# A change to a kernel

A Trainium2 kernel in raw Bass. Each change is traced through the code before it is run; then its result is given, and at the end why.

## The inputs

From the reference program:

~~~python
D_MODEL = 1024
BATCH = 1
SEQ = 512
DEPTH = 1
CHUNK = 64
D_MIX = D_MODEL
D_POOL = D_MIX // 2
D_LRU = D_MIX - D_POOL
POOL_WINDOWS = (2, 4, 8, 16)
POOL_GROUPS = len(POOL_WINDOWS)
POOL_GW = D_POOL // POOL_GROUPS
LRU_HEADS = 8
LRU_HD = D_LRU // LRU_HEADS
CONV_W = 4
LRU_C = 8.0
PEER_HEADS = 8
PEER_NKEYS = 128
PEER_N = PEER_NKEYS * PEER_NKEYS
PEER_DKEY = 256
PEER_TOPK = 16
PEER_BLOCK = 128
LN_EPS = 1e-5
ALPHA = (2.0 * DEPTH) ** 0.25
BETA = (8.0 * DEPTH) ** -0.25
kernel_name = "hybrid_pool_rglru_peer_deepnorm_adaln"
_drawn_inputs = setup_inputs
def setup_inputs(seed: int = 0) -> dict:
    key = jax.random.key(seed)
    ks = jax.random.split(key, 32)
    f32 = jnp.float32
    D = D_MODEL
    L = DEPTH
    def nrm(k, shape, s):
        return jax.random.normal(k, shape, f32) * s
    gate_slots = jnp.repeat(jnp.array([0.0, 0.0, 1.0, 0.0, 0.0, 1.0], f32), D)
    a_c = jax.random.uniform(ks[15], (L, D_LRU), f32, 0.9, 0.999)
    a0 = a_c ** (1.0 / LRU_C)
    return {
        "x": nrm(ks[0], (BATCH, SEQ, D), 1.0),
        "c": nrm(ks[1], (BATCH, D), 1.0),
        "ln0_g": 1.0 + nrm(ks[2], (D,), 0.02),
        "ln0_b": nrm(ks[3], (D,), 0.02),
        "ada_w": nrm(ks[4], (L, D, 6 * D), 0.2 * D ** -0.5),
        "ada_b": gate_slots + nrm(ks[5], (L, 6 * D), 0.02),
        "w_in": nrm(ks[6], (L, D, D_POOL + 2 * D_LRU), D ** -0.5),
        "pool_w": nrm(ks[7], (L, POOL_GROUPS, POOL_GW, POOL_GW), POOL_GW ** -0.5),
        "pool_scale": 1.0 + nrm(ks[8], (L, D_POOL), 0.02),
        "conv_w": nrm(ks[9], (L, CONV_W, 1, D_LRU), CONV_W ** -0.5),
        "conv_b": nrm(ks[10], (L, D_LRU), 0.02),
        "lru_wa": nrm(ks[11], (L, LRU_HEADS, LRU_HD, LRU_HD), LRU_HD ** -0.5),
        "lru_ba": nrm(ks[12], (L, LRU_HEADS, LRU_HD), 0.02),
        "lru_wx": nrm(ks[13], (L, LRU_HEADS, LRU_HD, LRU_HD), LRU_HD ** -0.5),
        "lru_bx": nrm(ks[14], (L, LRU_HEADS, LRU_HD), 0.02),
        "lru_lambda": jnp.log(a0) - jnp.log1p(-a0),
        "w_out": nrm(ks[16], (L, D_MIX, D), BETA * D_MIX ** -0.5),
        "ln1_g": 1.0 + nrm(ks[17], (L, D), 0.02),
        "ln1_b": nrm(ks[18], (L, D), 0.02),
        "peer_wq": nrm(ks[19], (L, D, PEER_HEADS * PEER_DKEY), D ** -0.5),
        "peer_k1": nrm(ks[20], (L, PEER_NKEYS, PEER_DKEY // 2), (PEER_DKEY // 2) ** -0.5),
        "peer_k2": nrm(ks[21], (L, PEER_NKEYS, PEER_DKEY // 2), (PEER_DKEY // 2) ** -0.5),
        "peer_u": nrm(ks[22], (L, PEER_N, D), D ** -0.5),
        "peer_v": nrm(ks[23], (L, PEER_N, D), BETA),
        "ln2_g": 1.0 + nrm(ks[24], (L, D), 0.02),
        "ln2_b": nrm(ks[25], (L, D), 0.02),
    }
def setup_inputs(seed=0):
    import zlib
    import numpy as np
    out = dict(_drawn_inputs(seed))
    spreads = {}
    factors = {'lru_ba': 19.445, 'lru_bx': 5.725, 'ln2_g': 8.167, 'ln2_b': 8.021, 'pool_scale': 2.791}
    for name, (base, spread) in spreads.items():
        noise = np.random.default_rng([zlib.crc32(name.encode()), seed]).standard_normal(out[name].shape)
        drawn = base * np.exp(spread * noise) if base else spread * noise
        out[name] = __import__('jax').numpy.asarray(drawn.astype(out[name].dtype))
    for name, factor in factors.items():
        out[name] = (out[name] * factor).astype(out[name].dtype)
    return out
~~~

## The kernel

This version passes the check below. Parts that the changes do not touch are left out, as marked.

~~~python
from contextlib import ExitStack
import concourse.bass as bass
from concourse import mybir
from concourse.alu_op_type import AluOpType as ALU
F32 = mybir.dt.float32
F32R = mybir.dt.float32r
F16 = mybir.dt.float16
U32 = mybir.dt.uint32
I32 = mybir.dt.int32
ACT = mybir.ActivationFunctionType
AX = mybir.AxisListType
P = 128
D = 1024
KD = D // P
S = 512
TB = S // P
DENSE = TB - 1
SD = DENSE * P
# ... lines 19 to 22 left out
CONV_W = 4
H = 8
DK = 256
NK = 128
K = 16
PICKS = H * K
CHUNK_C = 512
PIECES, SLOT_OF = zip(
# ... lines 31 to 40 left out
GATE_BANKS = {4: 6, 5: 5}
# ... lines 42 to 45 left out
ALPHA = 2.0 ** 0.25
LRU_C = 8.0
DROPPED = -3.0e38
PAD_P = max(WINDOWS)
PAD_C = 4
NT = NK
GT = 2
RT = 2 * GT
OUTS = 2 * DENSE
NGROUP = NT // GT
PER = 4
LOOPS = NGROUP // PER - 1
CLOSE = 2
# ... lines 59 to 61 left out
PICKS_AT = ((0, 0, 1, 1) + tuple(4 + c % 2 for c in range(PER, PER * AT_GELU))
            + tuple(4 + (c % 2 or c in (34, 46)) for c in range(PER * AT_GELU, PER * LOOPS)))
DH = D // 2
TOK = 2
PAIRS = 4
STEPS = DENSE * 2 * 4
# ... lines 68 to 71 left out
T_TURN, T_RANK, T_SCATTER, T_STORE = 35, 36, STEPS, 4
T_EARLY = T_RANK + T_SCATTER + T_STORE
GATE_UP = 2.0 ** 15
COLS = {}
_n = 0
for _name, _w in (("c", 8), ("ada_b", 48), ("ln0_g", 8), ("ln0_b", 8), ("ln1_g", 8), ("ln1_b", 8),
                  ("pool_scale", 4), ("conv_b", 4), ("lru_ba", 4), ("lru_bx", 4), ("lam", 4),
                  ("conv_w", 16)):
    COLS[_name] = (_n, _n + _w)
    _n += _w
NCOLS = _n
ROWS = ("ln0_g", "ln0_b", "ln1_g", "ln1_b", "ln2_g", "ln2_b", "gate1_b", "gate2_b")
FIN_PARTS = ((slice(0, D),),) * (DENSE - 1) + ((slice(0, D // 2), slice(D // 2, D)),) + ((slice(0, D),),)
BANKS_X = (2, 3, 4, 5, 6)
Z_LEAD = 4
BANKS_R = (4, 5, 6, 2, 4, 5, 6, 4)
NZ = 12
Z_BANKS = 4
Y_BANKS = 7
AT_NATURAL = 1
X_STORE = 5
STORE_PARTS = tuple(slice(a, a + NT // 8) for a in range(0, NT // 2, NT // 8))
PARTS = len(STORE_PARTS)
# ... lines 95 to 100 stand in the diff
C_ID, C_IOTA, C_ONE, C_MEAN, C_EPS, C_CNT = 0, P, 2 * P, 3 * P, 3 * P + 1, 3 * P + 2
NCONST = C_CNT + NG * PAD_P
class Chain:
    def __init__(self, eng, sem, reg=None, per=0):
        self.eng, self.sem, self.reg, self.per, self.n = eng, sem, reg, per, 0
    def link(self, ins):
        ins.then_inc(self.sem, 1)
        self.n += 1
        self.eng.wait_ge(self.sem, self.n if self.reg is None else self.reg * self.per + self.n)
def build(nc, x, cols, rows, consts, ada_w, w_in, w_out, wq, pool_w, wa, wx, k1t, k2t, ut, u, v, out):
    ctx = ExitStack()
    with ctx:
        def sb(name, shape, dt=F32):
            return ctx.enter_context(nc.sbuf_tensor(name, shape, dt))
        def sem(name):
            return ctx.enter_context(nc.semaphore(name))
        gates = nc.dram_tensor("gates_dram", [NT // 2, P, NST, 2 * STAGE_T], F32, kind="Internal").ap()
        x_dram = nc.dram_tensor("x_between_dram", [TB, P, D], F32, kind="Internal").ap()
        early = nc.dram_tensor("early_dram", [T_EARLY, P, SD], F32, kind="Internal").ap()
        bank = [ctx.enter_context(nc.psum_tensor(f"bank{i}", [P, 512], F32)) for i in range(8)]
        row_g = sb("row_g", [P, D])
        row_b = sb("row_b", [P, D])
        row_gate = sb("row_gate", [P, D])
        cst = sb("cst", [P, NCONST])
        col = sb("col", [P, NCOLS])
        mod = sb("mod", [P, 48])
        sc = sb("sc", [P, 96])
        st = sb("st", [P, TB, 2, 6])
        mv = sb("mv", [P, TB, 2])
        sd = sb("sd", [P, TB])
        rstd = sb("rstd", [P, TB])
        nmean = sb("nmean", [P, TB])
        h_hi = sb("h_hi", [P, KD, S], F32R)
        pick_at = sb("pick_at", [P, PICKS], I32)
        pick_w, dots, pick_g = (sb(n, [P, PICKS]) for n in ("pick_w", "dots", "pick_g"))
        before = ExitStack()
        ARENA = 23552
        wbuf = before.enter_context(nc.sbuf_tensor("wbuf", [P, SLOTS * KD * CHUNK_C], F32))
        arena = before.enter_context(nc.sbuf_tensor("arena", [P, ARENA], F32))
        xt = before.enter_context(nc.sbuf_tensor("xt", [P, TB, D], F32))
        ramp = before.enter_context(nc.sbuf_tensor("ramp", [P, NG, PAD_P], F32))
        hsum, hmean = (before.enter_context(nc.sbuf_tensor(n, [P, H, KD], F32)) for n in ("hsum", "hmean"))
        before.close()
        u_raw = sb("u_raw", [P, RT, KD, P])
        v_raw = sb("v_raw", [P, RT, D])
        first_rows = sb("first_rows", [P, 2, D])
        gate_in = sb("gate_in", [P, 2, NST, 2, STAGE_T])
        sb("gap0", [P, 512])
# ... lines 149 to 163 stand in the diff
        iota = cst[:, C_IOTA:C_IOTA + P]
        ones = cst[:, C_ONE:C_ONE + P]
        mean_col = cst[:, C_MEAN:C_MEAN + 1]
        eps = cst[:, C_EPS:C_EPS + 1]
        inv_count = cst[:, C_CNT:C_CNT + NG * PAD_P].rearrange("p (g w) -> p g w", g=NG)
        def vec(name, j=None):
            a, b = COLS[name]
            return col[:, a:b] if j is None else col[:, a + j:a + j + 1]
        silu_c = sc[:, 0:8]
        scale1, bias1, scale2, bias2 = (sc[:, 8 * n:8 * n + 8] for n in (1, 2, 3, 4))
        decay = sc[:, 40:44]
        ndecay = sc[:, 44:48]
        t4 = [sc[:, 48 + 4 * n:52 + 4 * n] for n in range(7)]
# ... lines 177 to 201 left out
        third = v_hi.rearrange("p r s d -> p (r s d)")[:, 0:2 * D].rearrange("p (w k n) -> p w k n", w=2, k=KD)
# ... lines 203 to 210 left out
        stage_b, tail = carve([(NT, STAGE_T), (5120,)])
        stage = [wbuf[:, KD * CHUNK_C:3 * KD * CHUNK_C].rearrange("p (a b) -> p a b", a=NT), stage_b]
# ... lines 213 to 224 left out
        x_back = u_raw.rearrange("p t k e -> p t (k e)")
# ... lines 226 to 228 left out
        def last_v(j):
            return tuple(t[:, 4 * j:4 * j + 4, :].rearrange("p (m k) n -> p m (k n)", m=2) for t in (h_hi, h_lo))
        def last_w(j):
            return tuple(t.rearrange("p g k e -> p (g k e)")[:, 2 * j * SD:2 * (j + 1) * SD]
                         .rearrange("p (m n) -> p m n", m=2) for t in (u_hi, u_lo))
        s_x = [sem(f"x_landed{n}") for n in range(TB)]
        s_piece = [sem(f"piece_landed{n}") for n in range(SLOTS)]
        s_u = [sem(f"u_landed{n}") for n in range(RT)]
        s_v = [sem(f"v_pair_landed{n}") for n in range(2)]
        s_g = [sem(f"gate_pair_landed{n}") for n in range(2)]
        s_early = [sem(f"early_landed{n}") for n in range(2)]
        s_spill = [sem(f"early_stored{n}") for n in range(GT)]
        s_cst, s_col, s_rows, s_gatew, s_keys, s_out = (
            sem(n) for n in ("cst_landed", "col_landed", "rows_landed", "gatew_landed", "keys_landed",
                             "out_stored"))
        s_stage = [sem(f"stage_stored{n}") for n in range(2)]
        s_last = [sem(f"last_gates_stored{n}") for n in range(PARTS)]
        s_grow = sem("late_gate_block_summed")
        s_late = [sem(f"late_ada_landed{n}") for n in range(2)]
        s_tap = sem("last_tap_ready")
        (s_zero, s_silu, s_modmm, s_sc, s_aggr, s_sd, s_ln, s_tr, s_hfull_v, s_hfull_a, s_zmm, s_zev, s_poolmm, s_pooly,
         s_poolev, s_conv, s_gmm, s_sig, s_absl, s_expl, s_decay, s_a, s_th, s_bsq, s_sqrt,
         s_lru, s_part, s_gatein, s_rowg, s_ymm, s_yres, s_x0mul, s_x0) = (
            sem(n) for n in (
# ... lines 253 to 258 left out
        (s_hmean, s_centre, s_qmm, s_qev, s_smm, s_sev, s_routed, s_e1e2, s_qsd,
         s_shift, s_exp, s_wt, s_hot, s_scmm, s_scev) = (
            sem(n) for n in (
# ... lines 262 to 265 left out
        s_hhi, s_hlo, s_uhi, s_ulo, s_vhi, s_vlo, s_whi, s_wlo, s_keyof = (
            sem(n) for n in ("h_hi_ready", "h_lo_ready", "u_hi_ready", "u_lo_ready", "v_hi_ready", "v_lo_ready",
                             "weighted_hi_ready", "weighted_lo_ready", "key_table_ready"))
        s_amm, s_act, s_w, s_vmm, s_acc, s_zacc, s_fsd, s_frs = (
            sem(n) for n in ("expert_summed", "expert_gelu", "expert_weighted", "value_summed", "value_added",
                             "picked_zeroed", "final_sd_ready", "final_times_gain"))
        s_fin = [sem(f"output{n}_ready") for n in range(TB)]
        s_wthi, s_wtlo = sem("weights_hi_ready"), sem("weights_lo_ready")
        s_onehot = sem("index_onehots_ready")
        s_first = sem("first_weights_landed")
        s_ulo_part = sem("first_chunks_of_low_input")
        s_half = [sem(f"first_half_of_piece_{j}_landed") for j in range(NSPLIT)]
        s_vg = sem("last_values_gated")
        s_nmean, s_ln0 = sem("mean_times_rstd"), sem("first_normalised")
        s_xs, s_xb, s_xl = sem("residual_stored"), sem("residual_back"), sem("last_residual_back")
        s_rows_of = [sem(f"picked_rows_landed{n}") for n in range(NBUF)]
        s_pick, s_used, s_hnmm, s_hnat, s_dotg, s_pickg = (
# ... lines 283 to 288 stand in the diff
                                                         "late_gate_step", "final_step", "final_stats"))
        src = {"ada": ada_w, "win": w_in, "wout": w_out, "wq": wq}
        at_piece = {p: n for n, p in enumerate(PIECES)}
        win_order = [j for name, j in PIECES if name == "win"]
        def piece(name, j):
            return piece_buf[:, SLOT_OF[at_piece[(name, j)]]]
        def wait_piece(eng, name, j):
            n = at_piece[(name, j)]
            eng.wait_ge(s_piece[SLOT_OF[n]], 16 * SLOT_OF[:n + 1].count(SLOT_OF[n]))
        def used_up(n):
            name, j = PIECES[n]
# ... lines 300 to 323 left out
        def _(sp):
            for tb in range(TB):
                sp.dma_start(xt[:, tb, :], x[tb * P:(tb + 1) * P, :]).then_inc(s_x[tb], 16)
            for n, (name, j) in enumerate(PIECES):
# ... lines 328 to 330 left out
                elif slot in SLOT_OF[:n]:
# ... lines 332 to 346 left out
            def store_early(i, c):
                tile = i * RT + c
                sp.wait_ge(s_act, i * RT + (c + 1))
# ... lines 350 to 392 left out
            for n in range(T_SCATTER):
# ... lines 394 to 400 left out
                if n == T_SCATTER - 2:
                    sp.wait_ge(s_stage[0], 16 * (PARTS * DENSE + 1))
# ... lines 403 to 427 left out
            def load_pair(i, c, late=True):
                if late:
                    load_u(i, T_EARLY + c)
                sp.wait_ge(s_vlo, i * PER + (c + 1))
                load_v(i, c + 2)
                sp.wait_ge(s_w, i * PER + (c + 1))
                load_gates(i, c + 2)
                sp.wait_ge(s_wlo, i * PER + (c + 1))
# ... lines 436 to 445 left out
            sp.wait_ge(s_ulo, NT)
            sp.dma_start(x_back[:, 0:DENSE, :], x_dram[0:DENSE].rearrange("t p d -> p t d")).then_inc(s_xb, 16)
            sp.wait_ge(s_fin[XB], 1)
            sp.dma_start(out[XB * P:(XB + 1) * P, :], x_last).then_inc(s_out, 16)
            for tb in range(DENSE):
                for n, part_of in enumerate(FIN_PARTS[tb]):
                    sp.wait_ge(s_fin[tb], n + 1)
                    sp.dma_start(out[tb * P:(tb + 1) * P, part_of], x_back[:, tb, part_of]).then_inc(s_out, 16)
            sp.wait_ge(s_out, 16 * sum(len(parts) for parts in FIN_PARTS))
        @block.gpsimd
        def _(pool):
            def load_rows(g, b, to=(row_g[:, :], row_b[:, :])):
                for row, name in zip(to, (g, b)):
                    r = ROWS.index(name)
                    pool.dma_start(row, rows[r:r + 1, :].to_broadcast([P, D])).then_inc(s_rows, 16)
            def load_gate_bias(name):
                r = ROWS.index(name)
                pool.dma_start(row_gate[:, :], rows[r:r + 1, :].to_broadcast([P, D])).then_inc(s_gatein, 16)
            for buf in (zp[:, :, 0:PAD_P], pa[:, :, 0:PAD_P], pb[:, :, 0:PAD_P], zx[:, :, 0:PAD_C], wab, wxb):
                pool.memset(buf, 0.0).then_inc(s_zero, 1)
            def affine(n):
                if n == 0:
                    pool.wait_ge(s_tr, 2 * KD)
                    pool.wait_ge(s_rows, 64)
                tb, cols_of = n // 2 % TB, slice(n % 2 * 512, n % 2 * 512 + 512)
                x_of = xt[:, tb, cols_of]
                if n < 2 * TB:
                    pool.tensor_tensor(x_of, x_of, row_g[:, cols_of], ALU.mult).then_inc(s_x0mul, 1)
                else:
                    pool.wait_ge(s_x0mul, n - 2 * TB + 1)
                    pool.tensor_tensor(x_of, x_of, row_b[:, cols_of], ALU.add).then_inc(s_x0, 1)
# ... lines 477 to 512 left out
            def split_u(i, c):
                pool.wait_ge(s_uhi, i * RT + (c + 1))
                for ks, done in ((slice(0, KD // 2), s_ulo_part), (slice(KD // 2, KD), s_ulo)):
# ... lines 516 to 532 left out
            def fetch(n):
                of, k = (u, v_rows)[n // PICKS], n % PICKS
                if n >= NBUF:
                    pool.wait_ge(s_used, n - NBUF + 1)
                pool.indirect_dma_start(row_buf(n), None, of, bass.IndirectOffsetOnAxis(ap=pick_at[:, k:k + 1], axis=0)
                                        ).then_inc(s_rows_of[n % NBUF], 16)
            v_rows = v.rearrange("t p d -> (t p) d")
            pool.wait_ge(s_pick, 1)
            pool.wait_ge(s_stage[0], 16 * (PARTS * DENSE + 1))
            pool.wait_ge(s_w, 1)
            for n in range(2):
                fetch(n)
            pool.wait_ge(s_part, 12)
            for n in range(2, 2 * PICKS):
                fetch(n)
            for o in range(OUTS):
                tb, cols_of = o // 2, slice(o % 2 * DH, (o % 2 + 1) * DH)
                pool.wait_ge(s_scaled, tb + 1)
# ... lines 551 to 556 stand in the diff
            act.dma_start(cst[:, :], consts).then_inc(s_cst, 16)
            act.wait_ge(s_col, 16)
            act.activation(silu_c, vec("c"), ACT.Silu).then_inc(s_silu, 1)
            act.wait_ge(s_absl, 1)
            act.activation(t4[2], t4[0], ACT.Exp, scale=-1.0).then_inc(s_expl, 1)
            def root_of_variance(nth, tb):
                act.wait_ge(s_aggr, TB * nth + tb + 1)
                act.activation(sd[:, tb:tb + 1], mv[:, tb, 1:2], ACT.Sqrt, bias=eps).then_inc(s_sd, 1)
            def modulate(stage_of, banks, scale, bias, chunks=range(KD)):
                base = KD * stage_of
                act.wait_ge(s_sc, stage_of + 1)
                for k in chunks:
                    act.wait_ge(s_tr, base + k + 1)
                    made = bank[banks[k % len(banks)]][:, :]
                    act.activation(h_hi[:, k, :], made, ACT.Identity,
                                   bias=bias[:, k:k + 1], scale=scale[:, k:k + 1]).then_inc(s_hhi, 1)
                    if k % 2:
                        if base + k >= 4:
                            act.wait_ge(s_hlo, base + k - 3)
                        act.activation(h_full[:, k % 4, :], made, ACT.Identity,
                                       bias=bias[:, k:k + 1], scale=scale[:, k:k + 1]).then_inc(s_hfull_a, 1)
            def hi_weights(n):
                if n < 2:
                    act.wait_ge(s_first, 16)
                elif n < NZ:
# ... lines 582 to 591 left out
                act.activation(split_of(n)[0], weights(n), ACT.Copy).then_inc(s_wthi, 1)
# ... lines 593 to 595 left out
            for tb in range(TB):
                act.wait_ge(s_nmean, tb + 1)
                act.activation(xt[:, tb, :], xt[:, tb, :], ACT.Identity, bias=nmean[:, tb:tb + 1],
                               scale=rstd[:, tb:tb + 1]).then_inc(s_ln0, 1)
# ... lines 600 to 605 left out
            def evict(n):
                act.wait_ge(s_zmm, n + 1)
                dst = (zx[:, n % 4, PAD_C:], zp[:, n % 4, PAD_P:], zg[:, n % 4, :])[n // 4]
                act.activation(dst, bank[n % Z_BANKS][:, :], ACT.Gelu_apprx_tanh if n >= 8 else ACT.Copy
                               ).then_inc(s_zev, 1)
            def last_tap(c):
                act.activation(xc[:, c, :], bank[c][:, :], ACT.Identity, bias=vec("conv_b", c),
                               scale=vec("conv_w", 4 * (CONV_W - 1) + c)).then_inc(s_tap, 1)
# ... lines 614 to 632 left out
            for c in range(4):
                act.activation(decayed[:, c, :], gr[:, c, :], ACT.Exp, scale=decay[:, c:c + 1]).then_inc(s_a, 1)
# ... lines 635 to 637 left out
            for c in range(4):
                act.activation(gr[:, c, :], gr[:, c, :], ACT.Tanh, scale=ndecay[:, c:c + 1]).then_inc(s_th, 1)
# ... lines 640 to 652 left out
            def centre(h):
                act.wait_ge(s_hmean, h + 1)
                w = piece("wq", h // 2)[:, :, (h % 2) * DK:(h % 2 + 1) * DK]
                for k in range(KD):
                    last = act.activation(w[:, k, :], w[:, k, :], ACT.Identity, bias=hmean[:, h, k:k + 1])
                last.then_inc(s_centre, 1)
# ... lines 659 to 688 left out
            def hi_u(i, c):
# ... lines 690 to 692 left out
                act.activation(u_hi[:, c % GT], u_raw[:, c % RT], ACT.Copy).then_inc(s_uhi, 1)
            def early_gelu(i, c, banks):
# ... lines 695 to 698 left out
                act.activation(gelu_out[:, c % GT, :], bank[banks[c % GT]][:, 0:SD], ACT.Gelu_apprx_tanh
                               ).then_inc(s_act, 1)
# ... lines 701 to 721 left out
            for n, (dst, scale) in enumerate(((i1T, 1.0), (i2T, 1.0), (wT[:, 0:2 * P], GATE_UP),
# ... lines 723 to 728 left out
                act.activation(dst[:, 0:SD // BATCH] if n < 2 else dst, made, ACT.Copy, scale=scale).then_inc(s_scev, 1)
# ... lines 730 to 732 left out
            for step in range(STEPS):
# ... lines 734 to 736 left out
                for q in range(4):
# ... lines 738 to 740 left out
                    act.activation(dst, bank[q][:, :].rearrange("p (t i) -> p t i", t=4), ACT.Copy,
                                   scale=1.0 / GATE_UP).then_inc(s_scev, 1)
                early_gelu(0, T_RANK + step, BANKS_SCATTER)
            def hi_v(i, c):
                act.wait_ge(s_v[c % 2], i * 32 + 16 * (c // 2 + 1))
                if c >= 2 or not isinstance(i, int) or i > 0:
                    act.wait_ge(s_vmm, i * PER + (c - 1))
                else:
                    act.wait_ge(s_last[c], 16)
                act.activation(v_hi[:, c % 2], v_raw[:, c % 2 * 2:c % 2 * 2 + 2, :], ACT.Copy).then_inc(s_vhi, 1)
            def late_gelu(i, c):
                act.wait_ge(s_amm, i * PER + (T_EARLY + c + 1))
                if c >= 2 or not isinstance(i, int) or i > 0:
                    act.wait_ge(s_wlo, i * PER + (c - 1))
                act.activation(w_raw[:, c % 2 * 2 + 1, :], bank[BANKS_SCATTER[c % 2]][:, 0:SD], ACT.Gelu_apprx_tanh
                               ).then_inc(s_act, 1)
            def hi_w(i, c):
                act.wait_ge(s_w, i * PER + (c + 1))
                if c >= 2 or not isinstance(i, int) or i > 0:
                    act.wait_ge(s_vmm, i * PER + (c - 1))
                act.activation(w_hi[:, c % 2], w_raw[:, c % 2 * 2:c % 2 * 2 + 2, :], ACT.Copy).then_inc(s_whi, 1)
# ... lines 762 to 766 left out
            for n in range(T_STORE):
                early_gelu(0, T_RANK + T_SCATTER + n, BANKS_SCATTER)
                if n == AT_NATURAL + 1:
                    act.wait_ge(s_part, 11)
                    for half in range(2):
                        act.wait_ge(s_hnmm, half + 1)
                        act.activation(h_nat[:, half * DH:(half + 1) * DH], bank[2 + half][:, :], ACT.Copy).then_inc(s_hnat, 1)
# ... lines 774 to 777 left out
            for c in range(PER):
                prepare(0, c)
            with act.Fori(1, AT_GELU) as i:
                for c in range(PER):
# ... lines 782 to 784 left out
            with act.Fori(AT_GELU, LOOPS) as i:
                for c in range(PER):
                    prepare(i, c)
            prepare(LOOPS, 0)
            late_gelu(LOOPS, 2)
            late_gelu(LOOPS, 3)
            act.wait_ge(s_amm, NT)
            for j in range(CLOSE):
                act.wait_ge(s_vg, j + 1)
                act.activation(last_v(j)[0], v_raw[:, 2 * j:2 * j + 2, :], ACT.Copy).then_inc(s_vhi, 1)
            for j in range(CLOSE):
                act.wait_ge(s_w, NGROUP - CLOSE + j + 1)
                act.activation(last_w(j)[0], w_raw[:, 2 * j:2 * j + 2, :], ACT.Copy).then_inc(s_whi, 1)
            act.wait_ge(s_xb, 16)
            for tb in range(DENSE):
                act.activation(x_back[:, tb, :], x_back[:, tb, :], ACT.Copy, scale=ALPHA).then_inc(s_scaled, 1)
            act.wait_ge(s_ff, 1)
            act.activation(sd[:, XB:XB + 1], mv[:, XB, 1:2], ACT.Sqrt, bias=eps).then_inc(s_fsd, 1)
# ... lines 803 to 808 stand in the diff
                pe.wait_ge(s_part, j + 1)
                if j in GATE_PIECES:
                    mm = pe.matmul(bank[GATE_BANKS[j]][:, :], ones, part[:, j % 2, :], start=True, stop=True)
                else:
                    at = 4 * j + (MOD_UPPER if j < NSPLIT else 0)
                    for m in range(4):
                        mm = pe.matmul(bank[7][:, at + m:at + m + 1], part[:, j % 2, m * P:(m + 1) * P],
                                       ones[:, 0:1], start=True, stop=True)
                mm.then_inc(s_modmm, 1)
            def spare(count, b):
                for _ in range(count):
# ... lines 820 to 826 left out
            def transposes(stage_of, banks, chunks=range(KD)):
                base = KD * stage_of
                pe.wait_ge(s_ln if stage_of else s_ln0, TB)
                for k in chunks:
# ... lines 831 to 834 left out
                    for tb in range(TB):
                        mm = pe.transpose(bank[banks[k % len(banks)]][:, tb * P:(tb + 1) * P],
                                          xt[:, tb, k * P:(k + 1) * P], ident)
                    mm.then_inc(s_tr, 1)
            def thrice(out, k, n, pairs):
                (a_hi, a_lo), (b_hi, b_lo) = pairs
                pe.matmul(out, a_hi, b_lo, start=(k == 0), stop=False)
                pe.matmul(out, a_lo, b_hi, start=False, stop=False)
                return pe.matmul(out, a_hi, b_hi, start=False, stop=(k == n - 1))
# ... lines 844 to 856 left out
            def z_chunk(n, k):
                w_hi_of, w_lo_of = split_of(n)
                mm = thrice(bank[n % Z_BANKS][:, :], k, KD, ((w_hi_of[:, k, :], w_lo_of[:, k, :]),
                                                             (h_hi[:, k, :], h_lo[:, k, :])))
                if k == KD - 1:
                    mm.then_inc(s_zmm, 1)
# ... lines 863 to 909 left out
            def mixer_output(n, chunks):
# ... lines 911 to 915 left out
                for k in chunks:
# ... lines 917 to 921 left out
                    mm = pe.matmul(bank[n % Y_BANKS][:, :], y_of[:, (n // 2) * P:(n // 2 + 1) * P],
                                   piece("wout", n % 2)[:, k, :], start=(k == 0), stop=(k == KD - 1))
                if KD - 1 in chunks:
                    mm.then_inc(s_ymm, 1)
# ... lines 926 to 947 left out
            for k in range(KD):
# ... lines 949 to 951 left out
                for half in range(2):
                    mm = query_chunk(0, half, k)
                    if k == KD - 1:
                        mm.then_inc(s_qmm, 1)
            def queries(h):
                for half in range(2):
                    pe.wait_ge(s_wtlo, NZ + 2 * h + half + 1)
                    pe.wait_ge(s_qev, h * 2 + (half - 1))
                    for k in range(KD):
                        mm = query_chunk(h, half, k)
                    mm.then_inc(s_qmm, 1)
            def scores(par, h, first, var_at):
# ... lines 964 to 971 left out
                for tb in range(TB):
                    for half in range(2):
                        mm = pe.matmul(bank[4][:, var_at(tb)], sq[:, par, half, tb * P:(tb + 1) * P], mean_col,
                                       start=(half == 0), stop=(half == 1))
                mm.then_inc(s_smm, 1)
# ... lines 977 to 990 left out
            def expert_inputs(i, c, b, free, chunks=range(KD)):
                in_parts = c < T_RANK
                if 0 in chunks:
                    pe.wait_ge(s_ulo_part if in_parts else s_ulo, i * RT + (c + 1))
                    if free is not None:
                        pe.wait_ge(s_act, free)
                for k in chunks:
                    if in_parts and k == KD // 2:
                        pe.wait_ge(s_ulo, i * RT + (c + 1))
                    mm = thrice(bank[b][:, 0:SD], k, KD, ((u_hi[:, c % GT, k, :], u_lo[:, c % GT, k, :]),
                                                          (h_hi[:, k, 0:SD], h_lo[:, k, 0:SD])))
                if KD - 1 in chunks:
                    mm.then_inc(s_amm, 1)
# ... lines 1004 to 1016 left out
            for n, (m, blocks) in enumerate(((e1, range(DENSE)), (e2, range(DENSE)), (wt, range(2)),
                                             (wt, range(2, DENSE)))):
                if n == 1:
                    pe.wait_ge(s_act, T_TURN - 1)
                for tb in blocks:
                    mm = pe.transpose(bank[n][:, tb * P:(tb + 1) * P], m[:, tb, :], ident)
                mm.then_inc(s_scmm, 1)
            def scatter(step):
                for q in range(4):
# ... lines 1026 to 1028 left out
                    for t in range(4):
# ... lines 1030 to 1032 left out
                        mm = pe.matmul(bank[q][:, t * P:(t + 1) * P], onehot[b][:, 1, pair, :, at],
                                       gate[b][:, 1, pair, :, at], start=False, stop=True)
                    mm.then_inc(s_scmm, 1)
            expert_inputs(0, T_TURN - 1, BANKS_RANK[(T_TURN - 1) % GT], None, range(AT_TURN, KD))
            for c in range(T_TURN, T_RANK):
                expert_inputs(0, c, BANKS_SCATTER[c % GT], c - (GT - 1))
            for step in range(STEPS):
                scatter(step)
                c = T_RANK + step
                expert_inputs(0, c, BANKS_SCATTER[c % GT], c - (GT - 1))
            for c in range(T_RANK + T_SCATTER, T_EARLY):
                expert_inputs(0, c, BANKS_SCATTER[c % GT], c - (GT - 1))
                if c == T_RANK + T_SCATTER + AT_NATURAL:
                    pe.wait_ge(s_scev, 4 + SD // 4)
                    for k in range(KD):
                        at = bank[2 + k // 4][:, k % 4 * P:(k % 4 + 1) * P]
                        pe.matmul(at, h_hi[:, k, SD:].bitcast(F32), ident, start=True, stop=False)
                        mm = pe.matmul(at, h_lo[:, k, SD:].bitcast(F32), ident, start=False, stop=True)
                        if k % 4 == 3:
                            mm.then_inc(s_hnmm, 1)
            def late_gate_block(g):
                pe.wait_ge(s_part, 11 + g // 4)
# ... lines 1055 to 1065 stand in the diff
                expert_inputs(i, T_EARLY + c + 1, BANKS_SCATTER[(c + 1) % 2], i * RT + (T_EARLY + c))
                pe.wait_ge(s_wlo, i * PER + (c + 1))
                pe.wait_ge(s_vlo, i * PER + (c + 1))
                for t in range(DENSE):
                    for half in range(2):
                        for j in range(2):
                            w_of, v_of = pair_of(c % 2, j)
                            mm = values(w_of, v_of, t, half, isinstance(i, int) and i + c + j == 0, False)
                mm.then_inc(s_vmm, 1)
            expert_inputs(0, T_EARLY, BANKS_SCATTER[0], T_EARLY - 1)
            pe.wait_ge(s_hnat, 2)
            for n in range(GATE_ROWS * PER):
                if 3 <= n < 11:
                    pe.wait_ge(s_rowg, 2 + n - 2)
                pair(n // PER, n % PER)
                if 1 <= n < 9:
                    late_gate_block(n - 1)
            with pe.Fori(GATE_ROWS, LOOPS) as i:
                for c in range(PER):
                    pair(i, c)
            for c in range(PER * LOOPS + 1, NGROUP):
                expert_inputs(0, T_EARLY + c, BANKS_SCATTER[c % 2], T_EARLY + c - 1)
            pe.wait_ge(s_wlo, NGROUP - CLOSE)
            pe.wait_ge(s_vlo, NGROUP - CLOSE)
            for o in range(OUTS):
                for q in range(CLOSE):
                    for j in range(2):
                        w_of, v_of = pair_of(q, j)
                        mm = values(w_of, v_of, o // 2, o % 2, False, q + j == CLOSE)
                mm.then_inc(s_vmm, 1)
            pe.wait_ge(s_wlo, NGROUP)
# ... lines 1097 to 1107 stand in the diff
            link = steps.link
            def block_stats(tb):
                for b in range(2):
                    last = ve.bn_stats(st[:, tb, b, :], xt[:, tb, b * 512:(b + 1) * 512])
                link(last)
                ve.bn_aggr(mv[:, tb, :], st[:, tb, :, :]).then_inc(s_aggr, 1)
            def mean_times_rstd(tb):
                ve.wait_ge(s_sd, tb + 1)
                link(ve.reciprocal(rstd[:, tb:tb + 1], sd[:, tb:tb + 1]))
                ve.wait_ge(s_aggr, tb + 1)
                ve.scalar_tensor_tensor(out=nmean[:, tb:tb + 1], in0=mv[:, tb, 0:1], scalar=-1.0,
                                        in1=rstd[:, tb:tb + 1], op0=ALU.mult, op1=ALU.mult).then_inc(s_nmean, 1)
            def normalise(nth, tb):
                ve.wait_ge(s_sd, TB * nth + tb + 1)
                link(ve.reciprocal(rstd[:, tb:tb + 1], sd[:, tb:tb + 1]))
                ve.wait_ge(s_aggr, TB * nth + tb + 1)
                ve.tensor_scalar(xt[:, tb, :], xt[:, tb, :], mv[:, tb, 0:1], rstd[:, tb:tb + 1],
                                 ALU.subtract, ALU.mult).then_inc(s_ln, 1)
            def partial_modulation(j, chunks=range(KD)):
                if 0 in chunks:
                    if j < NSPLIT:
                        ve.wait_ge(s_half[j], 16)
                    elif j < GATE_PIECES[2]:
# ... lines 1131 to 1137 left out
                for k in chunks:
# ... lines 1139 to 1144 left out
                    last = ve.scalar_tensor_tensor(out=part[:, j % 2, :], in0=src_of[:, k, :],
                                                   scalar=silu_c[:, k:k + 1], in1=part[:, j % 2, :],
                                                   op0=ALU.mult, op1=ALU.add)
                    if k < end - 1:
                        link(last)
                if end - 1 in chunks:
                    last.then_inc(s_part, 1)
            def add_gate_row():
                ve.wait_ge(s_gatein, 16)
                for b in range(2):
# ... lines 1155 to 1157 left out
                    ve.tensor_tensor(part_row, part_row, bank[GATE_BANKS[j]][:, :], ALU.add).then_inc(s_rowg, 1)
# ... lines 1159 to 1162 left out
            def scales(shift, scale, g, b, out_scale, out_bias):
# ... lines 1164 to 1167 left out
                ve.tensor_tensor(out_bias, out_bias, mod[:, shift:shift + 8], ALU.add).then_inc(s_sc, 1)
            def low_input(stage_of, banks, scale, bias, chunks=range(KD)):
                base = KD * stage_of
                ve.wait_ge(s_sc, stage_of + 1)
                for k in chunks:
                    full = h_full[:, k % 4, :]
                    ve.wait_ge(s_hhi, base + k + 1)
                    if k % 2 == 0:
                        if base + k >= 4:
                            ve.wait_ge(s_hlo, base + k - 3)
                        ve.tensor_scalar(full, bank[banks[k % len(banks)]][:, :], scale[:, k:k + 1],
                                         bias[:, k:k + 1], ALU.mult, ALU.add).then_inc(s_hfull_v, 1)
# ... lines 1180 to 1225 left out
            def convolve(channels):
                for t in range(CONV_W - 1):
                    for c in channels:
# ... lines 1229 to 1232 left out
                        last = ve.scalar_tensor_tensor(out=xc[:, c, :], in0=shifted, scalar=vec("conv_w", 4 * t + c),
                                                       in1=xc[:, c, :], op0=ALU.mult, op1=ALU.add)
                        if t == CONV_W - 2:
                            last.then_inc(s_conv, 1)
# ... lines 1237 to 1251 left out
            for c in range(4):
                ve.wait_ge(s_sig, 2 * c + 2)
                last = ve.tensor_tensor(xc[:, c, :], gi[:, c, :], xc[:, c, :], ALU.mult)
            link(last)
            for c in range(4):
                ve.wait_ge(s_a, c + 1)
                last = ve.tensor_tensor(gi[:, c, :], decayed[:, c, :], decayed[:, c, :], ALU.mult)
            link(last)
            low_weights_of(8)
            for c in range(4):
                ve.wait_ge(s_th, c + 1)
                ve.scalar_tensor_tensor(out=gi[:, c, :], in0=gi[:, c, :], scalar=1.0, in1=gr[:, c, :],
                                        op0=ALU.add, op1=ALU.mult).then_inc(s_bsq, 1)
# ... lines 1265 to 1272 left out
            for c in range(4):
                ve.wait_ge(s_sqrt, c + 1)
                last = ve.tensor_tensor(gi[:, c, :], gi[:, c, :], xc[:, c, :], ALU.mult)
            link(last)
            low_weights_of(10)
            for c in range(4):
                last = ve.tensor_tensor_scan(gr[:, c, :], decayed[:, c, :], gi[:, c, :], 0.0, ALU.mult, ALU.add)
# ... lines 1280 to 1284 left out
            for g, w in enumerate(WINDOWS):
                last = ve.tensor_tensor(ramp[:, g, :], bufs[g + 1][:, g, PAD_P:2 * PAD_P], inv_count[:, g, :], ALU.mult)
            link(last)
            for g, w in enumerate(WINDOWS):
                b = bufs[g + 1][:, g, PAD_P:]
                last = ve.scalar_tensor_tensor(out=b, in0=b, scalar=1.0 / w, in1=zp[:, g, PAD_P:],
# ... lines 1291 to 1299 left out
            def affine(tb):
                if tb == 0:
                    ve.wait_ge(s_tr, KD)
                    ve.wait_ge(s_rows, 32)
                link(ve.tensor_tensor(xt[:, tb, :], xt[:, tb, :], row_g[:, :], ALU.mult))
                ve.tensor_tensor(xt[:, tb, :], xt[:, tb, :], row_b[:, :], ALU.add).then_inc(s_x0, 1)
# ... lines 1306 to 1312 left out
            def last_residual(half):
# ... lines 1314 to 1316 left out
                piece_x = xt[:, tb, half * 512:(half + 1) * 512]
# ... lines 1318 to 1324 left out
            def last_normalise():
                tb = TB - 1
                ve.bn_aggr(mv[:, tb, :], st[:, tb, :, :]).then_inc(s_aggr, 1)
# ... lines 1328 to 1330 left out
                for half in range(2):
                    piece_x = xt[:, tb, half * 512:(half + 1) * 512]
                    ve.tensor_scalar(piece_x, piece_x, mv[:, tb, 0:1], rstd[:, tb:tb + 1],
                                     ALU.subtract, ALU.mult).then_inc(s_ln, 1)
            def residual(tb):
# ... lines 1336 to 1342 left out
                for half in range(2):
                    piece_x = xt[:, tb, half * 512:(half + 1) * 512]
                    last = ve.scalar_tensor_tensor(out=piece_x, in0=piece_x, scalar=ALPHA,
# ... lines 1346 to 1366 left out
            def top_k(parts, step, done=None):
                for val, idx, data in parts:
                    last = ve.max(val[:, 0:8], data)
# ... lines 1370 to 1372 left out
                for val, idx, data in parts:
                    last = ve.match_replace(data, val[:, 0:8], data, DROPPED)
                step(last)
                for val, idx, data in parts:
                    last = ve.max(val[:, 8:16], data)
                step(last)
                for val, idx, data in parts:
                    last = ve.max_index(idx[:, 8:16], val[:, 8:16], data)
# ... lines 1381 to 1386 left out
            def route(h):
                ve.wait_ge(s_sev, h * 2 + 2)
                last = top_k([(s_val[:, half, tb, :], s_pos[:, half, tb, :].bitcast(U32),
                               s_of[h][:, tb, half * NK:(half + 1) * NK])
                              for tb in range(TB) for half in range(2)], step)
                last.then_inc(s_routed, 1)
# ... lines 1393 to 1417 left out
                ve.tensor_reduce(e2[:, :, h * K:(h + 1) * K], eb, AX.X, ALU.add).then_inc(s_e1e2, 1)
# ... lines 1419 to 1480 left out
            def weigh(c):
                ve.wait_ge(s_early[c % 2], 16 * (c // 2 + 1))
                ve.wait_ge(s_g[c % 2], 16 * (c // 2 + 1))
                ve.wait_ge(s_act, T_EARLY + c + 1)
# ... lines 1485 to 1497 left out
            def picks(count):
                for n in range(done[0], done[0] + count):
# ... lines 1500 to 1512 left out
                    ve.scalar_tensor_tensor(out=picked[:, :], in0=rows_of, scalar=pick_g[:, k:k + 1], in1=picked[:, :],
                                            op0=ALU.mult, op1=ALU.add).then_inc(s_used, 1)
                done[0] += count
            def add_late_gate_block(g):
# ... lines 1517 to 1519 left out
                ve.tensor_tensor(part_row, part_row, bank[BANKS_SCATTER[g % 2]][:, SD:], ALU.add).then_inc(s_rowg, 1)
# ... lines 1521 to 1558 left out
            halves = (slice(0, DH), slice(DH, D))
# ... lines 1560 to 1565 left out
            c = PER * LOOPS
# ... lines 1567 to 1572 left out
            def final_stats(x_of, tb, half):
                return ve.bn_stats(st[:, tb, half, :], x_of[:, halves[half]])
            def final_times_gain(x_of, tb, nth):
                ve.wait_ge(s_ff, nth + 1)
                ve.scalar_tensor_tensor(out=x_of, in0=x_of, scalar=mv[:, tb, 0:1], in1=row_g[:, :],
                                        op0=ALU.subtract, op1=ALU.mult).then_inc(s_frs, 1)
            def final_output(x_of, tb, nth):
                ve.wait_ge(s_fsd, nth + 1)
                link(ve.reciprocal(rstd[:, tb:tb + 1], sd[:, tb:tb + 1]))
                ve.wait_ge(s_frs, nth + 1)
                for part_of in FIN_PARTS[tb]:
                    ve.scalar_tensor_tensor(out=x_of[:, part_of], in0=x_of[:, part_of],
                                            scalar=rstd[:, tb:tb + 1], in1=row_b[:, part_of], op0=ALU.mult, op1=ALU.add
                                            ).then_inc(s_fin[tb], 1)
# ... lines 1587 to 1591 left out
            for j in range(CLOSE):
                hi, lo = last_v(j)
                ve.wait_ge(s_vhi, NGROUP - CLOSE + j + 1)
                ve.tensor_tensor(lo, v_raw[:, 2 * j:2 * j + 2, :], hi.bitcast(F32), ALU.subtract).then_inc(s_vlo, 1)
            for j in range(CLOSE):
                hi, lo = last_w(j)
                ve.wait_ge(s_whi, NGROUP - CLOSE + j + 1)
                ve.tensor_tensor(lo, w_raw[:, 2 * j:2 * j + 2, :], hi.bitcast(F32), ALU.subtract).then_inc(s_wlo, 1)
            def evict(o):
                ve.wait_ge(s_vmm, PER * LOOPS + o + 1)
                ve.tensor_tensor(quad[:, o // 2, halves[o % 2]], bank[o][:, :], row_gate[:, halves[o % 2]], ALU.mult
# ... lines 1603 to 1605 left out
            ve.wait_ge(s_last_picked, 1)
            link(ve.scalar_tensor_tensor(out=x_last, in0=x_last, scalar=ALPHA, in1=picked[:, :], op0=ALU.mult, op1=ALU.add))
            final_stats(x_last, XB, 0)
            link(final_stats(x_last, XB, 1))
            ve.bn_aggr(mv[:, XB, :], st[:, XB, :, :]).then_inc(s_ff, 1)
            evict(1)
            ve.wait_ge(s_rows, 96)
            final_times_gain(x_last, XB, 0)
            evict(2)
            evict(3)
            final_output(x_last, XB, 0)
# ... lines 1617 to 1633 stand in the diff
    a[:, C_ID:C_ID + P] = np.eye(P)
    a[:, C_IOTA:C_IOTA + P] = np.arange(P)
    a[:, C_ONE:C_ONE + P] = 1.0
    a[:, C_MEAN] = 1.0 / DK
    a[:, C_EPS] = LN_EPS
    for g, w in enumerate(WINDOWS):
        for t in range(PAD_P):
            a[:, C_CNT + g * PAD_P + t] = 1.0 / min(t + 1, w)
    return a
def kernel(x, c, ln0_g, ln0_b, ada_w, ada_b, w_in, pool_w, pool_scale, conv_w, conv_b,
           lru_wa, lru_ba, lru_wx, lru_bx, lru_lambda, w_out, ln1_g, ln1_b,
# ... lines 1645 to 1655 left out
    rows = np.stack([np.asarray(a).reshape(D) for a in (
        ln0_g, ln0_b, ln1_g, ln1_b, ln2_g, ln2_b, np.asarray(ada_b)[0, 2 * D:3 * D], np.asarray(ada_b)[0, 5 * D:])])
    arrays = {
# ... lines 1659 to 1663 left out
        "ut": np.asarray(peer_u)[0].reshape(NGROUP, GT, P, KD, P).transpose(1, 0, 4, 3, 2).reshape(NT, P, KD, P),
        "v": np.asarray(peer_v)[0].reshape(NT, P, D),
# ... lines 1666 to 1669 left out
    out = nc.dram_tensor("out_dram", (S, D), F32, kind="ExternalOutput").ap()
# ... lines 1671 to 1673 left out
    return r.results[0]["out_dram"].reshape(1, S, D)
~~~

## The check

Each version is built for the chip and then run in the instruction-level simulator with its race detector on. The run must end, and the outputs must be finite and agree with the reference within bounds. A version can fail by a data race, a semaphore race, a deadlock, NaN or inf, wrong values, a read of memory that it has not written, or a refusal by the build. The simulator fills memory that was never written with NaN and refuses most reads of bytes that still belong to an earlier tile.

## Change 1, to the kernel above

~~~diff
--- before.py
+++ after.py
@@ -95,6 +95,8 @@
 assert sum(PICKS_AT[:PER * AT_GELU]) == PICKS and sum(PICKS_AT) == 2 * PICKS
 BANKS_RANK = (7, 1)
 BANKS_SCATTER = (7, 6)
+LAST_BANK_PARTS = (slice(0, D // 4), slice(D // 4, D // 2))
+LAST_BANKS = tuple(zip(LAST_BANK_PARTS, (OUTS - 1, BANKS_SCATTER[1])))
 AT_VAR = 12
 AT_EXP = T_TURN - 2
 AT_TURN = KD - 2
@@ -149,15 +151,16 @@
         quad = sb("quad", [P, TB, D])
         v_hi, v_lo = (sb(n, [P, 2, 2, D], F32R) for n in ("v_hi", "v_lo"))
         w_hi = sb("w_hi", [P, 2, 2, SD], F32R)
-        sb("gap1", [P, 720])
+        sb("gap1", [P, 768])
         w_lo = sb("w_lo", [P, 2, 2, S], F32R)
-        sb("gap2", [P, 816])
+        sb("gap2", [P, 768])
         u_hi, u_lo = (sb(n, [P, GT, KD, P], F32R) for n in ("u_hi", "u_lo"))
         h_lo = sb("h_lo", [P, KD, S], F32R)
         sb("gap3", [P, 2048])
         h_nat = sb("h_nat", [P, D])
         picked = sb("picked", [P, D])
         w_raw = sb("w_raw", [P, 2 * GT, SD])
+        st_last = sc[:, 0:24].rearrange("p (n s) -> p n s", n=4)
         GELU_AT = 21504
         gelu_out = arena[:, GELU_AT:GELU_AT + GT * SD].rearrange("p (g n) -> p g n", g=GT)
         ident = cst[:, C_ID:C_ID + P]
@@ -283,6 +286,7 @@
             sem(n) for n in ("picks_ready", "picked_rows_used", "natural_h_summed", "natural_h_ready", "dots_gelu",
                              "picks_weighted"))
         s_evict = sem("closing_bank_read")
+        s_rstd, s_timesr = sem("final_rstd_ready"), sem("final_times_rstd")
         s_last_picked = sem("picked_sum_gated")
         s_scaled, s_resid = sem("residual_block_times_alpha"), sem("residual_half_added")
         s_cv, s_cl, s_cs, s_cg, s_cf, s_ff = (sem(n) for n in ("vector_step", "route_step", "softmax_step",
@@ -551,6 +555,10 @@
                 pool.wait_ge(s_evict, o + 1)
                 pool.tensor_tensor(x_back[:, tb, cols_of], x_back[:, tb, cols_of], quad[:, tb, cols_of], ALU.add
                                    ).then_inc(s_resid, 1)
+            pool.wait_ge(s_rows, 96)
+            for tb in range(DENSE - 1):
+                pool.wait_ge(s_timesr, tb + 1)
+                pool.tensor_tensor(x_back[:, tb, :], x_back[:, tb, :], row_b[:, :], ALU.add).then_inc(s_fin[tb], 1)
         @block.scalar
         def _(act):
             act.dma_start(col[:, :], cols).then_inc(s_col, 16)
@@ -803,6 +811,11 @@
             for tb in range(DENSE):
                 act.wait_ge(s_ff, tb + 2)
                 act.activation(sd[:, tb:tb + 1], mv[:, tb, 1:2], ACT.Sqrt, bias=eps).then_inc(s_fsd, 1)
+                if tb < DENSE - 1:
+                    act.wait_ge(s_frs, tb + 2)
+                    act.wait_ge(s_rstd, tb + 1)
+                    act.activation(x_back[:, tb, :], x_back[:, tb, :], ACT.Copy, scale=rstd[:, tb:tb + 1]
+                                   ).then_inc(s_timesr, 1)
         @block.tensor
         def _(pe):
             def modulation(j):
@@ -1055,11 +1068,11 @@
                 pe.wait_ge(s_act, T_EARLY + g + 3)
                 pe.matmul(bank[BANKS_SCATTER[g % 2]][:, SD:], ones, part[:, g // 4, g % 4 * P:(g % 4 + 1) * P],
                           start=True, stop=True).then_inc(s_grow, 1)
-            def values(w_of, v_of, t, half, first, last):
+            def values(w_of, v_of, t, half, first, last, cols_of=slice(0, DH), to=None):
                 (wh, wl), (vh, vl) = w_of, v_of
-                t, d = slice(t * P, (t + 1) * P), slice(half * DH, (half + 1) * DH)
+                t, d = slice(t * P, (t + 1) * P), slice(half * DH + cols_of.start, half * DH + cols_of.stop)
                 o = 2 * (t.start // P) + half
-                return thrice(bank[o][:, :], 0 if first else 1, 2 if last else 3, ((wh[:, t], wl[:, t]), (vh[:, d], vl[:, d])))
+                return thrice(bank[o if to is None else to][:, 0:cols_of.stop - cols_of.start], 0 if first else 1, 2 if last else 3, ((wh[:, t], wl[:, t]), (vh[:, d], vl[:, d])))
             def pair_of(q, j):
                 return tuple(of[:, q, j, 0:SD] for of in (w_hi, w_lo)), tuple(of[:, q, j, :] for of in (v_hi, v_lo))
             def pair(i, c):
@@ -1097,11 +1110,15 @@
             pe.wait_ge(s_vlo, NGROUP)
             for o in range(OUTS):
                 pe.wait_ge(s_evict, o + 1)
-                for q in range(CLOSE):
-                    (wh, wl), (vh, vl) = last_w(q), last_v(q)
-                    for j in range(2):
-                        mm = values((wh[:, j], wl[:, j]), (vh[:, j], vl[:, j]), o // 2, o % 2, q + j == 0, q + j == CLOSE)
-                mm.then_inc(s_vmm, 1)
+                if o == OUTS - 1:
+                    pe.wait_ge(s_act, NT)
+                for cols_of, to in LAST_BANKS if o == OUTS - 1 else ((slice(0, DH), o),):
+                    for q in range(CLOSE):
+                        (wh, wl), (vh, vl) = last_w(q), last_v(q)
+                        for j in range(2):
+                            mm = values((wh[:, j], wl[:, j]), (vh[:, j], vl[:, j]), o // 2, o % 2, q + j == 0,
+                                        q + j == CLOSE, cols_of, to)
+                    mm.then_inc(s_vmm, 1)
         @block.vector
         def _(ve):
             steps = Chain(ve, s_cv)
@@ -1617,17 +1634,30 @@
             evict(4)
             evict(5)
             for tb in range(DENSE):
+                last_block = tb == DENSE - 1
+                stats = st_last if last_block else st[:, tb, :, :]
                 for half in range(2):
                     o = 2 * tb + half
-                    piece_x = x_back[:, tb, halves[half]]
                     ve.wait_ge(s_resid, o + 1)
-                    ve.wait_ge(s_vmm, PER * LOOPS + OUTS + o + 1)
-                    link(ve.tensor_tensor(piece_x, piece_x, bank[o][:, :], ALU.add))
-                    last = final_stats(x_back[:, tb, :], tb, half)
+                    for n, (part_of, b) in enumerate(LAST_BANKS if o == OUTS - 1 else ((slice(0, DH), o),)):
+                        piece_x = x_back[:, tb, half * DH + part_of.start:half * DH + part_of.stop]
+                        ve.wait_ge(s_vmm, PER * LOOPS + OUTS + o + 1 + n)
+                        link(ve.tensor_tensor(piece_x, piece_x, bank[b][:, 0:part_of.stop - part_of.start], ALU.add))
+                        if o == OUTS - 1:
+                            last = ve.bn_stats(stats[:, 2 + n, :], piece_x)
+                        elif last_block:
+                            for m, of in enumerate(LAST_BANK_PARTS):
+                                last = ve.bn_stats(stats[:, m, :], piece_x[:, of])
+                        else:
+                            last = ve.bn_stats(stats[:, half, :], piece_x)
                 link(last)
-                ve.bn_aggr(mv[:, tb, :], st[:, tb, :, :]).then_inc(s_ff, 1)
+                ve.bn_aggr(mv[:, tb, :], stats).then_inc(s_ff, 1)
                 final_times_gain(x_back[:, tb, :], tb, tb + 1)
-                final_output(x_back[:, tb, :], tb, tb + 1)
+                if last_block:
+                    final_output(x_back[:, tb, :], tb, tb + 1)
+                else:
+                    ve.wait_ge(s_fsd, tb + 2)
+                    ve.reciprocal(rstd[:, tb:tb + 1], sd[:, tb:tb + 1]).then_inc(s_rstd, 1)
 def constants():
     import numpy as np
     a = np.zeros((P, NCONST), np.float32)
~~~

### Trace

1. Hunks in order.
- `LAST_BANKS` = ((0:256), 5), ((256:512), 6), since `OUTS` = 6 and `BANKS_SCATTER[1]` = 6.
- `gap1` goes 720→768 and `gap2` 816→768, which moves `w_lo` by 48 floats.
- `st_last` is a view [P,4,6] of `sc[:, 0:24]`.
- New semaphores are `s_rstd` and `s_timesr`.
- GpSimd adds `row_b` to `x_back[:, 0..1]` and increments `s_fin`.
- ScalarE multiplies `x_back[:, 0..1]` by `rstd`.
- `values` gains `cols_of` and `to`. The closing PE loop splits o = 5 over banks 5 and 6.
- The closing VectorE loop follows the split and hands off `rstd` for blocks 0 and 1.

2. Do the `values` defaults preserve old calls? With `cols_of=slice(0, DH)` and `to=None`, d is half*512 to half*512+512 and the output is `bank[o][:, 0:512]`, the same as before. The closing call for o = 0..4 passes `to` = o. For o = 5, d is 512:768 into `bank[5][:, 0:256]`, then 768:1024 into `bank[6][:, 0:256]`. Each is 128 by 256, within one bank. For each part `first` is true at q+j = 0, giving start=True once, and `last` at q = j = 1. The first matmul in bank 6 clears that bank's bits, so nothing old is accumulated. Closed by `start=(k == 0)`.

3. Is bank 6 free when PE writes it? Two readers exist.
- GELU evictions: PE waits `pe.wait_ge(s_act, NT)`. `T_EARLY` = 36+24+4 = 64, and late tiles are 64 more (`NGROUP` = 64), so the last eviction is number 128 = `NT`. Tile 127 has c = 63, so it used `BANKS_SCATTER[1]` = 6, and its GELU is the 128th increment. The earlier `early_gelu`/`late_gelu` all count on the same in-order engine.
- Late gate blocks in `[:, SD:]`: the last is g = 7 (bank 6). PE waits at n = 10 for `s_rowg` 2+10-2 = 10, that is 2 + 8 blocks read.

Both readers precede the write. The PSUM bank rule of the Trainium skill (no two engines in one bank and quadrant at once) is therefore met: VectorE may read bank 5 while PE writes bank 6.

4. Could `s_act` ≥ 128 hang? ScalarE issues `late_gelu(LOOPS, 3)` before it waits for `s_amm` and the closing conversions. That GELU needs `s_amm` = 128, issued by PE before the closing loops, and an earlier `s_wlo`. PE reaches o = 5 only after `s_wlo` ≥ `NGROUP`, which itself needs the later ScalarE conversions. The wait adds no cycle.

5. `s_vmm` counts. Pairs give 60 and the earlier closing loop gives 66; then o = 0..4 reach 71, and o = 5 reaches 72 and 73. VectorE waits 60+6+o+1+n: 67 for o = 0, 71 for o = 4, 72 and 73 for o = 5. They match. Bank 5 is overwritten only after `s_evict` ≥ 6, which `evict(5)` supplies.

6. Statistics of block 2. At o = 4 `piece_x` is 0:512; two `bn_stats` on 256 columns each go to `stats` 0 and 1. At o = 5 parts 512:768 and 768:1024 go to `stats` 2 and 3. All four slots are written before `bn_aggr(mv[:, tb, :], stats)`. Each addition is linked before its `bn_stats`, and the last `bn_stats` is linked; the earlier ones precede linked instructions on VectorE's strict FIFO. The counts are equal, so the aggregate is the same 1024-element mean and variance. Blocks 0 and 1 still use two slots of `st`.

7. Does `st_last` destroy live data? `sc[:, 0:24]` is `silu_c`, `scale1`, `bias1`. `silu_c` is read by VectorE in `partial_modulation`, whose last `s_part` is 12. ScalarE reads `scale1`/`bias1` in `modulate`, which increments `s_hhi`; VectorE waits on it in `low_input`. The writes come at the kernel's end, on VectorE, after its own wait `ve.wait_ge(s_last_picked, 1)`, so they are ordered after both. Of the printed lines, none reads those columns later.

8. ScalarE handoff. `s_ff` is 1 for XB, then tb+2; the ScalarE wait is tb+2. `s_frs` is 1 for XB and tb+2 after `final_times_gain` of block tb. `s_rstd` is tb+1. For tb = 0: sqrt raises `s_fsd` to 2, VectorE's `ve.wait_ge(s_fsd, tb + 2)` passes, the reciprocal raises `s_rstd` to 1, and the Copy runs. For tb = 1 the values are 3, 3, 2. At tb = 2 only the sqrt runs, giving `s_fsd` = 4, and `final_output` waits nth+1 = 4. No circular wait: VectorE never waits for `s_timesr`.

9. Operand legality and order of the Copy. The Trainium skill's ScalarE page says scale may be a [128,1] per-partition pointer. Its table page notes special operand handling for Copy without forbidding a pointer scale. `rstd[:, tb:tb+1]` and `x_back` are fp32 in SBUF. `s_frs` orders the VectorE write of `x_back` before it; earlier `bn_stats` reads are ahead in the same queue.

10. GpSimd addition. It waits `s_rows` ≥ 96, the count VectorE already uses before the gain, so the final `row_b` has landed; then `s_timesr` ≥ tb+1. Both inputs are SBUF, with no PSUM. It increments `s_fin[0]` and `s_fin[1]` once; `FIN_PARTS` there has one entry, and SP waits for 1. Block 2 has two parts, both from VectorE's `final_output`. No `s_fin` has two producers. The result (x−mean)·g·rstd + b is unchanged.

11. Layout. 720+816 = 768+768 = 1536 floats, so the total and every tile from `u_hi` on stay. `w_lo` rows are 512 wide but the printed reads and `pair_of` use 0:384, so for these the new bytes per row are the first 48 floats of the old row's padding. For these reads the used bytes end at 1536+384 = 1920 of 2048; shifted by 48 that is 1968, still inside the old tile. Which arena view lies under that padding and is still live is in left-out lines; the printed ones name no such view.

12. Names and loop variables: `n`, `b`, `m`, `of`, `stats` are rebound only in the final VectorE loop, and the functions called there take arguments or their own locals. Two more semaphores are small against the 256 on the core, of which some are reserved.

13. No fault was found. The riskiest new access is PE's write into bank 6, closed by `pe.wait_ge(s_act, NT)` together with the earlier `s_rowg` waits. The residual doubt is the `w_lo` shift over hidden arena views. The forecast is a pass.

Verdict before the run: it passes the check (chance of passing: 84 in 100).

### Result

The version passed the check. It also gave the right result on a Trainium2 chip.

## Why change 1 passed

A near version failed with a data race:

~~~text
PsumBankConflict: PSUM bank conflict (core 0): DVE READ(bank5) and the earlier PE WRITE(bank5) both use PSUM bank 5, partitions 0-31, and nothing orders them: the earlier instruction is PE instruction #7208 and engine DVE is only synchronized with PE instructions through #7196.
Prior Instruction I-7660 :  PE Matmult out=[dt.float32@bank5_set+256:[[512, 128], [1, 256]]] in=[dt.float32r@h_hi_set+3840:[[4096, 128], [1, 256]], dt.float32r@u_hi_set+1408:[[2048, 128], [1, 128]]] start_tensor_calc=False stop_tensor_calc=True tile_size=(128, 128) tile_position=(0, 0)  update:S[value_summed]++1
[cut]
~~~

From that version to this one (the hunks that bear on the fault; one other is left out):

~~~diff
--- before.py
+++ after.py
@@ -97,4 +96,6 @@
 BANKS_RANK = (7, 1)
 BANKS_SCATTER = (7, 6)
+LAST_BANK_PARTS = (slice(0, D // 4), slice(D // 4, D // 2))
+LAST_BANKS = tuple(zip(LAST_BANK_PARTS, (OUTS - 1, BANKS_SCATTER[1])))
 AT_VAR = 12
 AT_EXP = T_TURN - 2
@@ -1068,9 +1069,9 @@
                 pe.matmul(bank[BANKS_SCATTER[g % 2]][:, SD:], ones, part[:, g // 4, g % 4 * P:(g % 4 + 1) * P],
                           start=True, stop=True).then_inc(s_grow, 1)
-            def values(w_of, v_of, t, half, first, last, cols_of=slice(0, DH)):
+            def values(w_of, v_of, t, half, first, last, cols_of=slice(0, DH), to=None):
                 (wh, wl), (vh, vl) = w_of, v_of
                 t, d = slice(t * P, (t + 1) * P), slice(half * DH + cols_of.start, half * DH + cols_of.stop)
                 o = 2 * (t.start // P) + half
-                return thrice(bank[o][:, cols_of], 0 if first else 1, 2 if last else 3, ((wh[:, t], wl[:, t]), (vh[:, d], vl[:, d])))
+                return thrice(bank[o if to is None else to][:, 0:cols_of.stop - cols_of.start], 0 if first else 1, 2 if last else 3, ((wh[:, t], wl[:, t]), (vh[:, d], vl[:, d])))
             def pair_of(q, j):
                 return tuple(of[:, q, j, 0:SD] for of in (w_hi, w_lo)), tuple(of[:, q, j, :] for of in (v_hi, v_lo))
@@ -1110,10 +1111,12 @@
             for o in range(OUTS):
                 pe.wait_ge(s_evict, o + 1)
-                for cols_of in LAST_BANK_PARTS if o == OUTS - 1 else (slice(0, DH),):
+                if o == OUTS - 1:
+                    pe.wait_ge(s_act, NT)
+                for cols_of, to in LAST_BANKS if o == OUTS - 1 else ((slice(0, DH), o),):
                     for q in range(CLOSE):
                         (wh, wl), (vh, vl) = last_w(q), last_v(q)
                         for j in range(2):
                             mm = values((wh[:, j], wl[:, j]), (vh[:, j], vl[:, j]), o // 2, o % 2, q + j == 0,
-                                        q + j == CLOSE, cols_of)
+                                        q + j == CLOSE, cols_of, to)
                     mm.then_inc(s_vmm, 1)
         @block.vector
@@ -1637,8 +1640,8 @@
                     o = 2 * tb + half
                     ve.wait_ge(s_resid, o + 1)
-                    for n, part_of in enumerate(LAST_BANK_PARTS if o == OUTS - 1 else (slice(0, DH),)):
+                    for n, (part_of, b) in enumerate(LAST_BANKS if o == OUTS - 1 else ((slice(0, DH), o),)):
                         piece_x = x_back[:, tb, half * DH + part_of.start:half * DH + part_of.stop]
                         ve.wait_ge(s_vmm, PER * LOOPS + OUTS + o + 1 + n)
-                        link(ve.tensor_tensor(piece_x, piece_x, bank[o][:, part_of], ALU.add))
+                        link(ve.tensor_tensor(piece_x, piece_x, bank[b][:, 0:part_of.stop - part_of.start], ALU.add))
                         if o == OUTS - 1:
                             last = ve.bn_stats(stats[:, 2 + n, :], piece_x)
~~~

The easiest place to break is the split closing output, o = 5. VectorE waits for `s_vmm` 72 and adds the first 256 columns while PE goes straight on to the second 256.

In the near version both parts used `bank[o][:, cols_of]`, that is bank 5. Its message names a DVE read of bank 5 and PE instruction #7208, which writes `bank5_set+256`. DVE was synchronized only through #7196. The gap is 12 instructions, the size of one part: 2 q × 2 j × 3 matmuls.

The columns were disjoint, but the Trainium skill's PSUM page says different engines collide on a bank and quadrant even at disjoint columns, and the message applies that rule by bank and partitions ("PSUM bank 5, partitions 0-31").

Here `LAST_BANKS = tuple(zip(LAST_BANK_PARTS, (OUTS - 1, BANKS_SCATTER[1])))` sends the second part to bank 6, and VectorE reads `bank[b]` with the same pairing. `pe.wait_ge(s_act, NT)` orders that write after the last GELU that evicts bank 6. Waits of 72 and 73 match the two increments.

The trace in hindsight. The forecast was right. Step 3 decided it: it states that VectorE may read bank 5 while PE writes bank 6, and it closes the GELU evictions at 128 and the late gate blocks at 10. Step 5's 72 and 73 recount correctly.

Step 3 is false in "Two readers exist": `add_gate_row` also reads `bank[GATE_BANKS[j]]`, and `GATE_BANKS` maps 4 to 6. Its two increments lie inside the same `s_rowg` count of 10, so the conclusion stands. Earlier phases use bank 6 too (`mixer_output` writes `bank[n % Y_BANKS]`), but the version before the change already reused the bank after them, for the expert tiles, and passed.

Step 11's doubt about arena views under the moved `w_lo` rested on left-out lines; the pass settles it for the simulated run. Step 9's Copy with a pointer scale ran correctly, on the chip too.

To carry over. When a result is split so that VectorE reads one part while PE writes the next, check that the parts lie in different PSUM banks (or at least different quadrants), not just different columns, and that the borrowed bank's last reader on each engine is waited for.
